# A change to a kernel

A Trainium2 kernel in raw Bass. Each change is traced through the code before it is run; then its result is given, and at the end why.

## The inputs

From the reference program:

~~~python
D_MODEL = 1024
BATCH = 1
SEQ = 256
DEPTH = 2
GRID_W = 64
N_MIXERS = 4
GROUP_WIDTH = D_MODEL // N_MIXERS
HEAD_DIM = 64
Q_BLOCK = 128
EPS = 1e-6
NA_HEADS = GROUP_WIDTH // HEAD_DIM
NA_WIN_ROWS = 8
NA_WIN_COLS = 16
DIFF_HEADS = GROUP_WIDTH // HEAD_DIM
DIFF_QK_DIM = HEAD_DIM // 2
DIFF_V_DIM = HEAD_DIM
GQA_HEADS = GROUP_WIDTH // HEAD_DIM
GQA_KV_HEADS = GQA_HEADS // 2
ROPE_THETA = 10000.0
MLA_HEADS = GROUP_WIDTH // HEAD_DIM
MLA_Q_LORA = GROUP_WIDTH
MLA_KV_LORA = GROUP_WIDTH // 2
MLA_NOPE_DIM = HEAD_DIM
MLA_ROPE_DIM = HEAD_DIM // 2
MLA_V_DIM = HEAD_DIM
D_FF = -(-8 * D_MODEL // (3 * 256)) * 256
IN_SIZES = (
    NA_HEADS * HEAD_DIM, NA_HEADS * HEAD_DIM, NA_HEADS * HEAD_DIM,
    DIFF_HEADS * 2 * DIFF_QK_DIM, DIFF_HEADS * 2 * DIFF_QK_DIM, DIFF_HEADS * DIFF_V_DIM,
    GQA_HEADS * HEAD_DIM, GQA_KV_HEADS * HEAD_DIM, GQA_KV_HEADS * HEAD_DIM,
    MLA_Q_LORA, MLA_KV_LORA, MLA_ROPE_DIM,
)
IN_WIDTH = sum(IN_SIZES)
A_HEADS = 8
TOP_K = 2
def setup_inputs(seed=0):
    out = dict(first_inputs(seed))
    for name, value in second_inputs(seed + 1).items():
        if name != "x":
            out[name + "_2"] = value
    return out
def setup_inputs(seed=0):
    import zlib
    import numpy as np
    out = dict(_drawn_inputs(seed))
    spreads = {}
    factors = {'gqa_q_norm': 4.39,
     'gqa_k_norm': 4.736,
     'mla_q_norm': 3.702,
     'ev_ckv_gain_2': 8.0,
     'ev_sinks_2': 64.0,
     'od_pe_k_2': 22.618,
     'od_pe_v_2': 4.062}
    for name, (base, spread) in spreads.items():
        noise = np.random.default_rng([zlib.crc32(name.encode()), seed]).standard_normal(out[name].shape)
        drawn = base * np.exp(spread * noise) if base else spread * noise
        out[name] = jnp.asarray(drawn.astype(out[name].dtype))
    for name, factor in factors.items():
        out[name] = (out[name] * factor).astype(out[name].dtype)
    return out
~~~

## The kernel

This version passes the check below. Parts that the changes do not touch are left out, as marked.

~~~python
import math
from contextlib import ExitStack, contextmanager
import numpy as np
import concourse.bass as bass
from concourse import mybir
F32 = mybir.dt.float32
U32 = mybir.dt.uint32
I32 = mybir.dt.int32
ALU = mybir.AluOpType
ACT = mybir.ActivationFunctionType
AX = mybir.AxisListType.X
P = 128
D = 1024
S = 256
# ... lines 15 to 36 left out
TILE = 32
FIRST = 3 * TILE
# ... lines 39 to 61 left out
    after = np.where(apart >= 0, f(0), f(NEG))
# ... lines 63 to 79 left out
class Lane:
# ... lines 81 to 98 left out
    def of(self, key, before=False):
        known = self.book["known"].get(key)
        if known is None:
            assert self.book["first"] or key[0] == "done", key
# ... lines 103 to 111 left out
    def own(self):
        sem, value = self.last or (self.landed, 16)
        if self.turn:
            return sem, self.turn[1] * self.book["step"].get((self.turn[0], sem.name), 0) + value
        return sem, value
    def back(self, what, n):
        if n < 0:
            return self.landed, 16
        if self.turn:
            first, last = self.book["span"].get((self.turn[0], what), (0, 0))
            if n < first:
                return self.of((*what, n + last + 1 - first), before=True)
# ... lines 124 to 140 left out
def plan(a):
# ... lines 142 to 145 left out
    def columns(w, width, k=KD, first=0):
        view = w.rearrange("(k p) c -> p k c", p=P)
        out = []
        for c0 in range(first, width, 512):
# ... lines 150 to 158 left out
    def stage(kind, **args):
        stages.append((kind, args))
# ... lines 161 to 166 left out
        groups, late = [], None
# ... lines 168 to 183 left out
    before = norm("pre", vec=a["pre_mix_norm"][0])
    for l in range(DEPTH):
        w_in = a["w_in"][l]
        stage("linear", lhs="hT", k=KD, blocks=columns(w_in, IN_W, first=1536), dst="proj", loose=True,
# ... lines 188 to 197 left out
        stage("linear", lhs="hT", k=KD, blocks=columns(w_in, 1024, first=512), dst="proj", loose=True)
# ... lines 199 to 204 left out
        stage("linear", lhs="hT", k=KD, blocks=columns(w_in, 1536, first=1024), dst="proj", loose=True)
        projected = len(stages) - 1
        preps, units, groups = [], [], []
# ... lines 208 to 213 left out
        groups.append(dict(slots=4, dv=HD, out=[(0, 4, "O", 0)]))
# ... lines 215 to 230 left out
        groups.append(dict(slots=4, dv=HD, out=[(0, 4, "O", 512)]))
# ... lines 232 to 240 left out
        groups.append(dict(slots=4, dv=HD, out=[(0, 4, "O", 768)]))
# ... lines 242 to 246 left out
        before = norm("rms2", vec=a["post_mix_norm"][l], vec2=a["pre_ffn_norm"][l])
# ... lines 248 to 273 left out
        groups = [dict(slots=2, dv=P, out=[(0, 2, "O", 256 * p)]) for p in range(2)]
# ... lines 275 to 290 left out
    preps, units, groups = [], [], []
# ... lines 292 to 303 left out
        groups.append(dict(slots=4, dv=HD, out=[(2 * m, 2, "O", 512 + 256 * m + P * g) for m in range(2)]))
# ... lines 305 to 309 left out
        groups.append(dict(slots=4, dv=HD, out=[(0, 4, "O", 256 * g)]))
# ... lines 311 to 314 left out
    before, _ = cross(0, layer_norm(0, 0, early=True))
    stage("ffn", groups=ffn(a["ff_w_gate_2"][0], a["ff_w_up_2"][0], a["ff_w_down_2"][0], D_FF), loose=True,
          turn=("X", before))
    before = layer_norm(0, 2)
# ... lines 319 to 324 left out
        stage("compress", n=n, w1=w1, w2=w2)
    stage("ended", preps=[dict(src="proj", pieces=[P * (2 * p + m) for m in range(2)], d=P, dst=("hT", 512 * p),
                               scale=HD ** -0.5) for p in range(4)])
    preps = [dict(src="proj", pieces=[1280, 1536], d=P, dst=("N", 1024), scale=1.0)]
    units, groups = [], []
    for p in range(8):
        tiles = [bias("causal", p + 8 * m) for m in range(2)]
        for branch in range(2):
            units.append(dict(needs=[0], group=p, dv=HD, causal=True, jobs=[
                dict(q=("hT", HD * m, HD, 256 * p), k=("N", HD * m, HD, 1024 + 256 * branch),
                     v=("proj", 1408 + 256 * branch + HD * m), slot=2 * m + branch, bias=tiles[m])
                for m in range(2)]))
        groups.append(dict(slots=4, dv=HD, gated=p))
    stage("attend", preps=preps, units=units, sets=groups, turn_at={11: (0, 4, 1), 15: (1, 5, 3)})
    attended = len(stages) - 1
    out(a["od_w_out_2"][0], [0, (2, 6, 5), 4, 1, 5, (3, 7, 7), 2, 6, 3, 7],
        waits={2: ("normed", attended, 5), 3: ("normed", attended, 7)})
    before, attended = cross(1, layer_norm(1, 0, early=True))
    stage("linear", lhs="hT", k=KD, blocks=columns(a["moe_w_router_2"][0], EXPERTS), dst="logits", loose=True,
          turn=("X", before), lead=1)
    stage("route", attended=attended, logits=len(stages) - 1, loose=True)
    per = D_EXP // 512
    flat = [{"w": 512} for _ in range(EXPERTS * per)]
    def gate_up(i):
        e, g = divmod(i, per)
        for key, name in (("gate", "moe_w_gate_2"), ("up", "moe_w_up_2")):
            flat[i][key] = block(a[name][0, e].rearrange("(k p) c -> p k c", p=P)[:, :, 512 * g:512 * g + 512], P, KD, 512)
    def lower(i):
        e, g = divmod(i, per)
        flat[i]["down"] = block(a["moe_w_down_2"][0, e, 512 * g:512 * g + 512, :].rearrange("(k p) c -> p k c", p=P),
                                P, 4, D)
    for q in range(0, len(flat) + 2, 2):
        for i in (q, q + 1):
            if i < len(flat):
                gate_up(i)
            if q:
                lower(i - 2)
    stage("first_slots", groups=flat)
# ... lines 363 to 369 stand in the diff
        if kind == "attend":
            units = args["units"]
            last = {j["bias"]: (n, m) for n, u in enumerate(units) for m, j in enumerate(u["jobs"])}
            for n, u in enumerate(units):
                u["first"] = n == 0 or units[n - 1]["group"] != u["group"]
                u["last"] = n == len(units) - 1 or units[n + 1]["group"] != u["group"]
                for m, j in enumerate(u["jobs"]):
                    j["bias_last"] = last[j["bias"]] == (n, m)
            args["prep_at"] = {}
            for m in range(len(args["preps"])):
                first = min(n for n, u in enumerate(units) if m in u["needs"])
                args["prep_at"].setdefault(max(first - 2, -1), []).append(m)
    return stages, blocks, biases, vectors
def build(nc, a, out, book, cut=None):
    stages, blocks, biases, vectors = plan(a)
    if cut is not None:
        stages = stages[:cut] + [("store_x", {})]
    expert_stages = [s for kind, s in stages if kind == "experts"]
    used_blocks = {b[0] for _, s in stages for b in s.get("blocks", [])}
    for _, s in stages:
        for g in s.get("groups", []):
            for x in (g if isinstance(g, list) else [g]):
                used_blocks |= {x["gate"], x["up"], x["down"]}
        used_blocks |= {s[k] for k in ("uk", "uv", "w1", "w2") if k in s}
    blocks = blocks[:max(used_blocks | {-1}) + 1]
    used_bias = {s["bias"] for _, s in stages if "bias" in s} | {j["bias"] for _, s in stages for u in s.get("units", []) for j in u["jobs"]}
    biases = biases[:max([b for b in used_bias if b is not None], default=-1) + 1]
    vectors = vectors[:max([s[k] for _, s in stages for k in ("vec", "vec2", "gain", "shift") if k in s], default=-1) + 1]
    with ExitStack() as ctx:
        def sb(name, shape, dt=F32):
            return ctx.enter_context(nc.sbuf_tensor(name, shape, dt))
        ps = {(r, n): ctx.enter_context(nc.psum_tensor(f"ps_{r}{n}", [P, 512], F32))
              for r, size in RINGS.items() for n in range(size)}
        book["sems"] = {}
        def sem(name):
            book["sems"][name] = ctx.enter_context(nc.semaphore(name))
            return book["sems"][name]
        a_full, a_free, d_full, d_free, s_full, s_free, x_full, x_free = (
            sem(n) for n in ("a_full", "a_free", "d_full", "d_free", "s_full", "s_free", "x_full", "x_free"))
# ... lines 409 to 419 left out
        dve_order, act_order, pool_order, exped, maxed = (
            sem(n) for n in ("dve_order", "act_order", "pool_order", "exped", "maxed"))
# ... lines 422 to 426 left out
        proj = sb("proj", [P, T, IN_W])
# ... lines 428 to 442 left out
        gate_t = sb("gate_t", [P, T, 48])
# ... lines 444 to 458 left out
        slot_row = window[:, 0:P]
        xs = [buf[:, 0:2 * KD * FIRST].rearrange("p (k s) -> p k s", k=KD) for buf in (
            hT[:, :, :].rearrange("p k s -> p (k s)"), N[:, :, :].rearrange("p t c -> p (t c)"))]
        pick2 = flat[:, 2048:2048 + 2 * T * FIRST].rearrange("p (t e s) -> p t e s", t=T, e=2)
        weigh2 = flat[:, 2560:2560 + 2 * T * FIRST].rearrange("p (t e s) -> p t e s", t=T, e=2)
# ... lines 464 to 466 left out
        gives = PR[0:FIRST, 0].rearrange("p a t s -> p (a t s)").rearrange("p (b e s) -> p b e s", b=2, e=2)
        hid_a = PT[:, 1, 0]
        hid_b = PT[:, 1, 1]
        place = small[:, 16:32].rearrange("p (t e) -> p t e", t=T)
# ... lines 471 to 533 left out
            return ps[r, n % RINGS[r]], n
        def emptied(lane, r, n):
            return lane.back(("free", r), n - RINGS[r])
        def leave(lane, n):
            lane.mark(("done", lane.name, n))
        def skewed(line, t):
            return bass.AP(line_d.tensor, line * P * 512 + 127 + P * (T - 1 - t), [[511, P], [1, S]])
        @block.sync
        def _(sp):
            lane = Lane(book, "sync", x_landed[0])
            for t in range(T):
                sp.dma_start(X[:, t, :], a["x"][0, t * P:(t + 1) * P, :]).then_inc(*lane.tick(x_landed[t], ("x", t), by=16))
                if t == 0:
                    sp.dma_start(vec[:, 0, :], vectors[0].unsqueeze(0).broadcast_to([P, D])).then_inc(
                        *lane.tick(first_vec_landed, ("vec", 0), by=16))
            def load(n, src):
                _, p, k, c = blocks[n]
                dst = slots[0:p, n % SLOTS, 0:k * c].rearrange("p (k c) -> p k c", k=k)
                with nc.allow_non_contiguous_dma(reason="narrow weights"):
                    sp.dma_start(dst, src).then_inc(*lane.tick(slot_landed[n % SLOTS], ("weights", n), by=16))
            for n in range(expert_stages[0]["first"] if expert_stages else len(blocks)):
                if n >= SLOTS:
                    sp.wait_ge(*lane.of(("used", n - SLOTS)))
                load(n, blocks[n][0])
            def expert(e, groups):
                gate, up, down = (w[0, bass.ds(e, 1)].rearrange("e (k p) c -> p (e k) c", p=P) for w in (
                    a["moe_w_gate_2"], a["moe_w_up_2"], a["moe_w_down_2"]))
                order = []
                for g, group in enumerate(groups):
                    c0 = 512 * g
                    order += [(group["gate"], gate[:, :, c0:c0 + 512]), (group["up"], up[:, :, c0:c0 + 512]),
                              (group["down"], down[:, 4 * g:4 * g + 4, :])]
                for n, src in sorted(order, key=lambda x: x[0]):
                    sp.wait_ge(*lane.back(("used",), n - SLOTS))
                    load(n, src)
            for s in expert_stages:
                for n in range(max(s["first"] - SLOTS, 0), s["first"]):
                    sp.wait_ge(*lane.of(("used", n)))
# ... lines 572 to 578 stand in the diff
                with sp.Else():
                    added = {sem.name: count for sem, count in lane.since(start)}
                    for n in range(s["first"] - SLOTS, s["first"]):
                        landed = slot_landed[n % SLOTS]
                        sp.wait_ge(*lane.of(("weights", n)))
                        sp.sem_inc(landed, added[landed.name])
            for t in range(T):
                for c in (0, 512):
                    sp.wait_ge(*lane.of(("last", t, c)))
                    sp.dma_start(out[0, t * P:(t + 1) * P, c:c + 512], X[:, t, c:c + 512]).then_inc(
                        *lane.tick(stored, ("stored",), by=16))
            sp.wait_ge(*lane.own())
        @block.gpsimd
        def _(pool):
            lane = Lane(book, "gpsimd", x_landed[0])
            with nc.allow_non_contiguous_dma(reason="small tables"):
                pool.dma_start(ident[:, :], a["c_ident"]).then_inc(*lane.tick(ident_landed, ("ident",), by=16))
                pool.wait_ge(*lane.of(("weights", 0)))
                for dst, src in ((onehot, a["c_bucket"]), (table, a["rel_table_2"]),
                                 (line_mask, a["c_line"].unsqueeze(0).broadcast_to([16, 2, 512])),
                                 (window[:, :], a["c_window"]),
                                 (rope_t[:, :, :, :, :].rearrange("p t a b c -> p t (a b c)"),
                                  a["c_rope"].rearrange("(t p) a b c -> p t (a b c)", p=P))):
                    pool.dma_start(dst, src).then_inc(*lane.tick(const_landed, ("const",), by=16))
                todo = []
                first_ffn = [kind for kind, _ in stages].index("ffn") if any(k == "ffn" for k, _ in stages) else -1
                for n, (kind, s) in enumerate(stages):
                    if n == first_ffn:
                        todo.append(("lines", n, None))
                    if kind == "small":
                        todo.append(("small", n, s["l"]))
                    if kind == "mem":
                        todo.append(("mem", n, None))
                    if kind == "latent_norm":
                        todo.append(("latent", n, None))
                    if kind == "compress":
                        todo.append(("pe", n, s["n"]))
                    for k in ("vec", "vec2", "gain", "shift"):
# ... lines 617 to 628 left out
                def tables():
                    for l in range(DEPTH):
# ... lines 631 to 633 left out
                        pool.wait_ge(*lane.own())
# ... lines 635 to 637 left out
                        pool.wait_ge(*lane.own())
                        pool.dma_start(table_d[l], padded.unsqueeze(1).broadcast_to([4 * NEAR, GRID_W, P])).then_inc(*lane.tick(table_stored, ("table_stored", l), by=16))
                    pool.wait_ge(*lane.of(("table_stored", DEPTH - 1)))
                for what, n, m in todo:
# ... lines 642 to 663 left out
                    elif what == "index":
                        pool.wait_ge(*lane.of(("done", "vector", stages[n][1]["attended"])))
                        pool.wait_ge(*lane.of(("done", "tensor", stages[n][1]["attended"])))
                        for dst, src in ((small[:, 0:8], spread(a["c_index"][0])), (slot_row, spread(a["c_slot"][0])),
# ... lines 668 to 682 left out
                    else:
# ... lines 684 to 688 left out
                        if kind == "na":
# ... lines 690 to 699 left out
                            pool.wait_ge(*lane.own())
# ... lines 701 to 711 left out
        def _(pe):
# ... lines 713 to 800 left out
            def attend(s, stage_n):
# ... lines 802 to 830 left out
                def values(u):
                    unit = units[u]
                    g, dv = unit["group"], unit["dv"]
                    if unit["first"]:
# ... lines 835 to 925 left out
            def down(group, n_group, pair, accs, first, final, tiles=range(T), ends=True):
                v = slot(group["down"])
                nf = group["w"] // P
                for f in range(nf):
                    if f % 2 == 0:
                        pe.wait_ge(*lane.of(("hidden", pair - (nf - 1) // 2 + f // 2)))
                    for t in tiles:
                        for half in range(2):
                            r, b, n = accs[t][half]
                            start, stop = first and f == 0, final and f == nf - 1
# ... lines 936 to 1050 left out
            def gather(g):
                pe.wait_ge(*lane.of(("picked", 2 * g)))
                for k0 in range(0, KD, 2):
                    b, n = bank(lane, "a")
                    pe.wait_ge(*emptied(lane, "a", n))
                    for k in range(k0, k0 + 2):
                        for t in range(T):
                            last = pe.matmul(b[:, (k - k0) * 2 * FIRST:(k - k0 + 1) * 2 * FIRST], X[:, t, k * P:(k + 1) * P],
                                             pick2[:, t].rearrange("p e s -> p (e s)"), start=(t == 0), stop=(t == T - 1))
                    last.then_inc(*lane.tick(a_full, ("full", "a", n), ("gathered", 2 * g), ("gathered", 2 * g + 1)))
            def turn_weights(g):
                pe.wait_ge(*lane.of(("weighed", g)))
                b, n = bank(lane, "a")
                pe.wait_ge(*emptied(lane, "a", n))
                for e in range(2):
                    for t in range(T):
                        last = pe.transpose(b[0:FIRST, (e * T + t) * P:(e * T + t + 1) * P], weigh2[:, t, e, :], ident[:, :])
                last.then_inc(*lane.tick(a_full, ("full", "a", n), ("weigh_turned", 2 * g), ("weigh_turned", 2 * g + 1)))
            def scatter(m):
                pe.wait_ge(*lane.of(("give", m)))
                pe.wait_ge(*lane.of(("y_e", m)))
                for t in range(T):
                    for half in range(2):
                        b, n = bank(lane, "s")
                        pe.wait_ge(*emptied(lane, "s", n))
                        pe.matmul(b[:, :], gives[:, m // 2 % 2, m % 2, t * P:(t + 1) * P],
                                  y_e[0:FIRST, 512 * half:512 * half + 512], start=True, stop=True).then_inc(
                            *lane.tick(s_full, ("full", "s", n), ("given", m)))
            def first_slots(groups):
                per = len(groups) // EXPERTS
                x_of = [xs[i // per // 2 % 2][:, :, i // per % 2 * FIRST:(i // per % 2 + 1) * FIRST] for i in range(len(groups))]
# ... lines 1082 to 1091 left out
                def down(i):
# ... lines 1093 to 1104 left out
                    for f in (0, 2):
                        first, final = at == 0 and f == 0, at == per - 1 and f == 2
                        for o in range(2):
                            for j, (c, half) in enumerate(((0, 0), (1, 0), (2, 0), (2, 1))):
                                last = pe.matmul(b0[TILE * j:TILE * j + TILE, :], mine(f + o, c),
                                                 v[:, f + o, 512 * half:512 * half + 512], start=(first and o == 0),
# ... lines 1111 to 1113 left out
                        for j, (c, o) in enumerate(((0, 0), (1, 0), (0, 1), (1, 1))):
                            last = pe.matmul(b1[TILE * j:TILE * j + TILE, :], mine(f + o, c), v[:, f + o, 512:1024],
                                             start=first, stop=final)
# ... lines 1117 to 1163 left out
            def expert(groups):
                m = state["pass"]
                state["pass"] += 1
                pe.wait_ge(*lane.of(("picked", m)))
# ... lines 1168 to 1226 left out
            for n, (kind, s) in enumerate(stages):
                ring_at[n] = dict(lane.ring)
                if kind == "lines":
                    pe.wait_ge(*lane.of(("const",)))
                    b, m = bank(lane, "d")
                    pe.wait_ge(*emptied(lane, "d", m))
                    pe.matmul(b[0:16, :], table, onehot, start=True, stop=True).then_inc(*lane.tick(d_full, ("full", "d", m)))
                elif kind in ("turn", "linear", "attend", "ffn", "index_scores", "latent_heads", "compress", "first_slots",
                              "experts", "ended") and not s.get("loose"):
                    pe.wait_ge(*lane.of(("done", "scalar", n - 1)))
                    pe.wait_ge(*lane.of(("done", "vector", n - 1)))
                    pe.wait_ge(*lane.of(("done", "gpsimd", n - 1)))
                for engine, before in s.get("after", []):
                    pe.wait_ge(*lane.of(("done", engine, before)))
                if kind == "turn":
                    turn(s)
                elif kind == "mem":
                    pe.wait_ge(*lane.of(("mem",)))
                    turn(dict(src="O", chunks=KD))
                elif kind == "linear":
                    if s["lhs"] == "memT":
                        pe.wait_ge(*lane.of(("memT",)))
                    linear(s, n)
                elif kind == "out":
                    out(s, n)
                elif kind == "attend":
                    attend(s, n)
                elif kind == "ffn":
                    ffn(s, n)
                elif kind == "index_scores":
                    index_scores(n)
                elif kind == "latent_heads":
                    latent_heads(s, n)
                elif kind == "compress":
                    compress(s, n)
                elif kind == "ended":
                    ended_branch(s, n)
                elif kind == "first_slots":
                    first_slots(s["groups"])
# ... lines 1266 to 1272 stand in the diff
                    with pe.Else():
                        pe.wait_ge(*before)
                        for sem, count in lane.since(start):
                            pe.sem_inc(sem, count)
                elif kind == "route":
                    route()
                leave(lane, n)
        @block.scalar
        def _(act):
            lane = Lane(book, "scalar", x_landed[0])
            state = {"pair": 0, "root": 0, "pass": 0, "e_group": 0}
            def root():
                r = state["root"]
                state["root"] += 1
                act.wait_ge(*lane.of(("variance", r)))
                w = book["width"].get(r, 1)
                act.activation(stat[:, 0:w], stat[:, 0:w], ACT.Sqrt).then_inc(*lane.tick(act_order, ("root", r)))
            def turn(s, *keys):
                dst = named[s["dst"]]
                for k0 in range(0, s["chunks"], 2):
                    b, n = bank(lane, "a")
                    act.wait_ge(*lane.of(("full", "a", n)))
                    w = min(2, s["chunks"] - k0)
                    act.activation(dst[:, k0:k0 + w, :].rearrange("p k s -> p (k s)"), b[:, 0:w * S], ACT.Copy).then_inc(*lane.tick(a_free, ("free", "a", n), *keys))
            def norm_roots(s):
                for _ in range(2 if s["mode"] == "rms2" else 1):
                    root()
            def turn_tile(s, stage_n, t):
                for k0 in (0, 4):
                    b, n = bank(lane, "s")
                    act.wait_ge(*lane.of(("full", "s", n)))
                    act.activation(hT[:, k0:k0 + 4, t * P:(t + 1) * P], b[:, :].rearrange("p (k s) -> p k s", k=4),
                                   ACT.Copy).then_inc(*lane.tick(a_free, ("free", "s", n), ("hT", stage_n, t)))
                norm_s = stages[s["turn"][1]][1]
                if t == 0 and not norm_s["early"]:
                    norm_roots(norm_s)
            def turned_out(chunks, *keys):
# ... lines 1310 to 1407 left out
            def gathered(g):
                for k0 in range(0, KD, 2):
                    b, n = bank(lane, "a")
                    act.wait_ge(*lane.of(("full", "a", n)))
                    act.activation(xs[g % 2][:, k0:k0 + 2, :].rearrange("p k s -> p (k s)"), b[:, 0:4 * FIRST],
                                   ACT.Copy).then_inc(*lane.tick(a_free, ("free", "a", n), ("xg", 2 * g), ("xg", 2 * g + 1)))
            def weights_turned(g):
# ... lines 1415 to 1418 left out
                act.activation(gives[:, g % 2].rearrange("p e s -> p (e s)"), b[0:FIRST, :], ACT.Copy).then_inc(
# ... lines 1420 to 1489 left out
            for n, (kind, s) in enumerate(stages):
                lane.ring.update(ring_at[n])
                if kind in ("turn", "linear", "attend", "ffn", "first_slots", "experts", "index_scores", "latent_heads",
# ... lines 1493 to 1524 left out
                            act.wait_ge(*lane.of(("indexed", h - 2)))
                        plain(SC[:, h % 2, :, 0:S], 512, P, ("relu", h), func=ACT.Relu, scale=HD ** -0.5)
                elif kind == "latent_heads":
                    plain(cT, S)
                    for pair in range(4):
                        if pair >= 2:
                            act.wait_ge(*lane.of(("latent_scored", pair - 2)))
                        plain(QK[0:HD, pair % 2, :, :].rearrange("p a n -> p (a n)"), 512, HD, ("latent_turned", pair))
                        plain(hT[:, 2 * pair:2 * pair + 2, :].rearrange("p k s -> p (k s)"), 512, scale=HD ** -0.5)
                    for t in range(T):
                        plain(VC[:, t, :], 512)
                elif kind == "gates":
                    act.wait_ge(*lane.own())
                    act.activation(gate_t[:, :, :], proj[:, :, 1792:1840], ACT.Exp, scale=-1.0).then_inc(*lane.tick(act_order, ("gate_exp",)))
                elif kind == "compress":
                    plain(QK[0:HD, 0, :, :].rearrange("p a n -> p (a n)"), 512, HD)
                    plain(PET, 32, HD, ("compress_turned", s["n"]))
                    act.wait_ge(*lane.of(("gelu_arg", s["n"])))
                    act.activation(GEL[:, 4, 0:2 * CMP], GEL[:, 3, 0:2 * CMP], ACT.Exp,
                                               scale=-2.0 * math.sqrt(2.0 / math.pi)).then_inc(*lane.tick(act_order, ("gelu_exp", s["n"])))
                    if s["n"] == 0:
                        b, m = bank(lane, "a")
                        act.wait_ge(*lane.of(("full", "a", m)))
                        for g in range(2):
                            act.activation(KC[HD * g:HD * g + HD, CMP * g:CMP * g + CMP],
                                           b[HD * g:HD * g + HD, CMP * g:CMP * g + CMP], ACT.Copy).then_inc(
                                *lane.tick(a_free, ("free", "a", m)))
                elif kind == "ended":
                    for m, item in enumerate(s["preps"]):
                        prepare(item, ("prep", n, m))
                    act.wait_ge(*lane.of(("ended_arg",)))
                    act.activation(cmp_sc, cmp_sc, ACT.Exp).then_inc(*lane.tick(act_order, ("ended_exp",)))
                    plain(PTC.rearrange("p k n -> p (k n)"), 512, 8 * CMP, ("ended_turned",))
                elif kind == "route":
                    act.wait_ge(*lane.of(("route_arg",)))
                    act.activation(route[:, 32:34], route[:, 32:34], ACT.Exp).then_inc(*lane.tick(act_order, ("route_exp",)))
                elif kind == "first_slots":
                    first_slots(s["groups"])
# ... lines 1563 to 1569 stand in the diff
                    with act.Else():
                        act.wait_ge(*before)
                        for sem, count in lane.since(start):
                            act.sem_inc(sem, count)
                leave(lane, n)
        @block.vector
        def _(dve):
            lane = Lane(book, "vector", x_landed[0])
            state = {"pair": 0, "root": 0, "group": 0, "pass": 0, "e_group": 0}
            def do(ins, *keys, sem=dve_order):
                ins.then_inc(*lane.tick(sem, *keys))
                dve.wait_ge(*lane.own())
            def post(ins, *keys, sem=dve_order):
                ins.then_inc(*lane.tick(sem, *keys))
            def start_root(width, source, scale, eps):
                r = state["root"]
                state["root"] += 1
                book["width"][r] = width
                do(dve.tensor_scalar(stat[:, 0:width], source, scale, eps, ALU.mult, ALU.add), ("variance", r))
                return r
            def end_root(width, r):
                dve.wait_ge(*lane.of(("root", r)))
                do(dve.reciprocal(stat[:, 0:width], stat[:, 0:width]))
            def inv_root(width, source, scale, eps):
                end_root(width, start_root(width, source, scale, eps))
            def squares(src, width, scratch):
                for t in range(T):
                    do(dve.tensor_tensor_reduce(scratch[:, t, 0:width], src[:, t, :], src[:, t, :], 1.0, 0.0,
                                                ALU.mult, ALU.add, stat[:, 32 + t:33 + t]))
            def use_vec(m):
                dve.wait_ge(*lane.of(("vec", m)))
                return vec[:, m % VEC_SLOTS, :]
            def norm(s, stage_n):
                mode = s["mode"]
                for t in range(T):
                    x, y = X[:, t, :], N[:, t, :]
                    tile = ("tile", stage_n, t)
                    mu = stat[:, 32:33]
# ... lines 1608 to 1612 left out
                    if mode in ("rms1", "rms2"):
# ... lines 1614 to 1620 left out
                        for (r, b, n), half in zip(accs, halves):
                            post(dve.scalar_tensor_tensor(y[:, half], b[:, :], stat[:, 0:1], w[:, half], ALU.mult, ALU.mult),
                                 ("free", r, n), ("vec_used", s["vec"]), sem=emptying[r])
                        dve.wait_ge(*lane.own())
# ... lines 1625 to 1644 left out
            def last_norm(s):
                g, shift = use_vec(s["gain"]), use_vec(s["shift"])
                dve.wait_ge(*lane.own())
# ... lines 1648 to 1654 left out
                for t in range(T):
                    for c in (0, 512):
                        o, x = O[:, t, c:c + 512], X[:, t, c:c + 512]
                        post(dve.scalar_tensor_tensor(x, o, stat[:, 32 + 2 * t:33 + 2 * t], g[:, c:c + 512],
                                                      ALU.subtract, ALU.mult), ("vec_used", s["gain"]))
                    end_root(1, r)
                    for c in (0, 512):
                        x = X[:, t, c:c + 512]
                        post(dve.scalar_tensor_tensor(x, x, stat[:, 0:1], shift[:, c:c + 512], ALU.mult, ALU.add),
                             ("vec_used", s["shift"]), ("last", t, c))
                    if t == 0:
                        dve.wait_ge(*lane.own())
# ... lines 1667 to 1729 left out
            def attend(s, stage_n):
# ... lines 1731 to 1733 left out
                def maxima(u):
                    unit = units[u]
                    for j, job in enumerate(unit["jobs"]):
                        b, n, r = score_bank[stage_n, u, j]
                        if job["bias"] is None:
                            dve.wait_ge(*lane.of(("full", r, n)))
                            post(dve.tensor_reduce(negmax[:, u % 4, j, :], b[:, :].rearrange("p (t k) -> p t k", t=T),
# ... lines 1741 to 1744 left out
                        if job.get("selected"):
                            for t in range(T):
                                keys = seen(unit, t)
                                ins = dve.tensor_tensor(tile[:, t, 0:keys], tile[:, t, 0:keys], score[:, t, 0:keys],
                                                        ALU.add)
                                post(ins)
                            dve.wait_ge(*lane.own())
                        dve.wait_ge(*lane.of(("full", r, n)))
                        for t in range(T):
# ... lines 1754 to 1758 left out
                            first = small[:, 136 + job["sink"]:137 + job["sink"]] if "sink" in job else 3e38
                            post(dve.tensor_tensor_reduce(got, got, tile[:, t, 0:keys], -1.0, first, ALU.add, ALU.min,
                                                          negmax[:, u % 4, j, t:t + 1]), *done, sem=maxed)
                    if "sink" in unit["jobs"][0]:
                        dve.wait_ge(*lane.own())
                        for j, job in enumerate(unit["jobs"]):
                            post(dve.tensor_scalar(sunk[:, u % 4, j, :], negmax[:, u % 4, j, :],
                                                   small[:, P + job["sink"]:P + job["sink"] + 1], None, ALU.add),
                                 ("sinks", stage_n, u))
                def normed(g):
# ... lines 1769 to 1783 left out
                    if "gated" in group:
                        p = group["gated"]
                        by2 = r.rearrange("p (t m s) -> p t m s", t=T, m=2)
                        gate = gate_t[:, :, :].rearrange("p t (m q b) -> p t m q b", m=2, b=3)[:, :, :, p, 1:3]
# ... lines 1788 to 1798 left out
                    for at, (s0, k, name, c) in enumerate(group["out"]):
                        o = named[name][:, :, c:c + k * dv].rearrange("p t (s c) -> p t s c", c=dv)
                        ins = dve.tensor_tensor(o, got[:, :, s0:s0 + k, :],
                                                by[:, :, s0:s0 + k].unsqueeze(3).broadcast_to([P, T, k, dv]), ALU.mult)
                        done = [("free", "x", n), ("normed", stage_n, g)] if at == len(group["out"]) - 1 else []
                        post(ins, *done, sem=x_free)
                def combine(l):
                    init = 0.8 - 0.6 * math.exp(-0.3 * l)
                    dve.wait_ge(*lane.of(("lambda_exp", l)))
                    dve.wait_ge(*lane.own())
# ... lines 1809 to 1840 left out
            def ended_branch(s):
# ... lines 1842 to 1854 left out
                gate = gate_t[:, :, :].rearrange("p t (m q b) -> p t q m b", m=2, b=3)[:, :, :, :, 0]
# ... lines 1856 to 1859 left out
                for t in range(T):
                    for c in range(2):
# ... lines 1862 to 1865 left out
                        post(dve.tensor_copy(o, b[:, :].rearrange("p (q m c) -> p q m c", q=4, m=2)), ("free", r, n),
                             sem=emptying[r])
            def select(s):
# ... lines 1869 to 1873 left out
                for t in range(T):
# ... lines 1875 to 1883 left out
                    do(dve.tensor_scalar(equal, score[:, t, :], stat[:, 15:16], None, ALU.is_equal))
# ... lines 1885 to 1888 left out
            def compress(s):
# ... lines 1890 to 1902 left out
                if s["n"] == 1:
                    b, n = bank(lane, "d")
                    dve.wait_ge(*lane.of(("full", "d", n)))
                    for t in range(T):
                        got = b[:, 240 * t:240 * t + 240].rearrange("p (n m q) -> p q m n", n=CMP, m=2)
                        late = ended[:, t, :].unsqueeze(1).unsqueeze(1).broadcast_to([P, 8, 2, CMP])
                        post(dve.tensor_tensor(cmp_bias[:, 240 * t:240 * t + 240].rearrange("p (q m n) -> p q m n", q=8, m=2),
# ... lines 1910 to 1928 left out
            def route_tokens(s):
                dve.wait_ge(*lane.of(("index",)))
                top = route[:, 0:16].rearrange("p (t e) -> p t e", t=T)
                where = route[:, 16:32].bitcast(U32).rearrange("p (t e) -> p t e", t=T)
                at = route[:, 40:56].rearrange("p (t e) -> p t e", t=T)
                second = route[:, 56:72].rearrange("p (t e) -> p t e", t=T)
                post(dve.memset(every, 1.0))
                for t in range(T):
                    dve.wait_ge(*lane.of(("lin", s["logits"], 0, t)))
                    do(dve.max(top[:, t, :], logits[:, t, :]))
                    do(dve.max_index(where[:, t, :], top[:, t, :], logits[:, t, :]))
                    do(dve.tensor_copy(at[:, t, :], where[:, t, :]))
                    do(dve.tensor_scalar(chosen[:, t, :], small[:, 0:8], at[:, t, 0:1], None, ALU.is_equal))
                    do(dve.tensor_scalar(second[:, t, :], small[:, 0:8], at[:, t, 1:2], None, ALU.is_equal))
                    do(dve.tensor_tensor(gate_t[:, t, 0:8], chosen[:, t, :], second[:, t, :], ALU.add))
                    do(dve.tensor_copy(gate_t[:, t, 8:16], chosen[:, t, :]))
                    do(dve.tensor_copy(chosen[:, t, :], gate_t[:, t, 0:8]), ("chosen",))
                do(dve.tensor_tensor(route[:, 32:34], top[:, :, 1], top[:, :, 0], ALU.subtract), ("route_arg",))
                do(dve.tensor_scalar(place, chosen, 1024.0, -1024.0, ALU.mult, ALU.add))
                b, n = bank(lane, "d")
                dve.wait_ge(*lane.of(("full", "d", n)))
                do(dve.tensor_tensor(place, place, b[:, 0:16].rearrange("p (t e) -> p t e", t=T), ALU.add))
                picks(0)
                do(dve.tensor_copy(loads[:, 0:EXPERTS], b[:, 16:24]))
                do(dve.tensor_reduce(loads[:, EXPERTS:EXPERTS + 1], b[:, 16:24], AX, ALU.max), ("free", "d", n),
                   ("loads", 0), sem=d_free)
                dve.wait_ge(*lane.of(("route_exp",)))
                do(dve.tensor_scalar(route[:, 34:36], route[:, 32:34], 1.0, None, ALU.add))
                do(dve.reciprocal(route[:, 34:36], route[:, 34:36]))
                do(dve.tensor_tensor(route[:, 36:38], route[:, 32:34], route[:, 34:36], ALU.mult))
                for t in range(T):
                    do(dve.tensor_scalar(second[:, t, :], second[:, t, :], route[:, 36 + t:37 + t], None, ALU.mult))
                    do(dve.scalar_tensor_tensor(gate_t[:, t, 0:8], gate_t[:, t, 8:16], route[:, 34 + t:35 + t],
                                                second[:, t, :], ALU.mult, ALU.add))
                weights(0)
                for t in range(T):
                    post(dve.tensor_scalar(O[:, t, :], X[:, t, :], ALPHA, None, ALU.mult))
            def picks(g):
                if g:
                    dve.wait_ge(*lane.of(("gathered", 2 * g - 1)))
# ... lines 1969 to 1984 stand in the diff
                b, n = bank(lane, "x")
                dve.wait_ge(*lane.of(("full", "x", n)))
                post(dve.tensor_copy(y_e[0:FIRST, 0:512], b[0:FIRST, :]), sem=x_free)
                post(dve.tensor_copy(y_e[64:FIRST, 512:1024], b[FIRST:P, :]), ("free", "x", n), sem=x_free)
                b, n = bank(lane, "x")
                dve.wait_ge(*lane.of(("upper", m)))
                dve.wait_ge(*lane.of(("full", "x", n)))
                post(dve.tensor_tensor(y_e[0:64, 512:1024], upper, b[0:64, :], ALU.add), ("free", "x", n), ("y_e", m),
                     ("summed", m), sem=x_free)
            def gather_out(m):
                for t in range(T):
                    for half in range(2):
                        b, n = bank(lane, "s")
                        dve.wait_ge(*lane.of(("full", "s", n)))
                        y = O[:, t, 512 * half:512 * half + 512]
                        dve.tensor_tensor(y, y, b[:, :], ALU.add).then_inc(
                            *lane.tick(s_free, ("free", "s", n)))
            def first_slots(groups):
                per = len(groups) // EXPERTS
                pairs = len(groups) // 2
                for q in range(pairs + 1):
                    i0, i1 = 2 * q, 2 * q + 1
                    for m in scattered_at(q, per):
                        gather_out(m)
                    for g in gathered_at(q, per):
                        picks(g)
                        weights(g)
                    if q < pairs:
                        if q:
                            dve.wait_ge(*lane.of(("hid_read", q - 1)))
                        b, n = bank(lane, "d")
                        dve.wait_ge(*lane.of(("silu_1", q)))
                        post(dve.tensor_tensor(hidden[96:P, 0, :], gated[96:P, 0, :], b[96:P, :], ALU.mult),
                             ("free", "d", n), sem=d_free)
                        b, n = bank(lane, "d")
                        post(dve.tensor_tensor(hidden[0:64, 0, :], gated[0:64, 0, :], b[0:64, :], ALU.mult),
                             ("free", "d", n), ("hid_a", q), sem=d_free)
                    if ended_at(i0 - 2, per):
                        outcome((i0 - 2) // per)
                    if q < pairs:
                        b, n = bank(lane, "s")
                        dve.wait_ge(*lane.of(("silu_2", q)))
                        post(dve.tensor_tensor(hidden[64:P, 1, :], gated[64:P, 1, :], b[64:P, :], ALU.mult))
                        post(dve.tensor_tensor(hidden[0:32, 1, :], gated[0:32, 1, :], b[0:32, :], ALU.mult),
# ... lines 2029 to 2033 left out
            def expert(groups, start, e):
# ... lines 2035 to 2038 left out
                for t in range(T):
                    at = place[:, t, bass.ds(e, 1)]
                    do(dve.tensor_scalar(pick[:, m % 2, t, :], slot_row, float(start), at, ALU.add, ALU.is_equal))
                    do(dve.tensor_scalar(weigh[:, m % 2, t, :], pick[:, m % 2, t, :], gate_t[:, t, bass.ds(e, 1)],
                                         None, ALU.mult), ("picked", m))
# ... lines 2044 to 2080 left out
            for n, (kind, s) in enumerate(stages):
# ... lines 2082 to 2100 left out
                elif kind == "mla_keys":
                    mla_keys()
                elif kind == "attend":
                    attend(s, n)
                elif kind == "latent_norm":
                    dve.wait_ge(*lane.of(("latent",)))
                    c = proj[:, :, 512:640]
                    squares(c, P, SQ[:, 0])
                    inv_root(T, stat[:, 32:34], 1.0 / P, LN_EPS)
                    for t in range(T):
                        do(dve.scalar_tensor_tensor(c[:, t, :], c[:, t, :], stat[:, t:t + 1], small[:, 0:P],
                                                    ALU.mult, ALU.mult))
                    for t in range(T):
                        do(dve.tensor_copy(O[:, t, 0:512].rearrange("p (q m c) -> p m q c", q=4, m=2),
                                           proj[:, t, 1224:1736].rearrange("p (m q c) -> p m q c", q=4, m=2)))
                    do(dve.tensor_scalar(proj[:, :, 1216:1224], proj[:, :, 1216:1224], 8 ** -0.5, None, ALU.mult))
                elif kind == "index_scores":
                    do(dve.memset(score, 0.0))
                    for h in range(8):
                        dve.wait_ge(*lane.of(("relu", h)))
                        for t in range(T):
                            do(dve.scalar_tensor_tensor(score[:, t, :], SC[:, h % 2, t, 0:S],
                                                        proj[:, t, 1216 + h:1217 + h], score[:, t, :],
                                                        ALU.mult, ALU.add), ("indexed", h))
                elif kind == "select":
                    select(s)
                elif kind == "gates":
                    dve.wait_ge(*lane.of(("gate_exp",)))
                    do(dve.tensor_scalar(gate_t[:, :, :], gate_t[:, :, :], 1.0, None, ALU.add))
                    do(dve.reciprocal(gate_t[:, :, :], gate_t[:, :, :]))
                elif kind == "compress":
                    compress(s)
                elif kind == "ended":
                    ended_branch(s)
                elif kind == "route":
                    route_tokens(s)
                elif kind == "ffn":
                    ffn(s["groups"])
# ... lines 2139 to 2145 stand in the diff
                    with dve.Else():
                        dve.wait_ge(*before)
                        for sem, count in lane.since(start):
                            dve.sem_inc(sem, count)
                leave(lane, n)
def new_book(old=None):
    old = old or {}
    return {"first": not old, "known": old.get("new", {}), "new": {}, "step": old.get("step_new", {}), "step_new": {},
            "span": old.get("span_new", {}), "span_new": {}, "width": old.get("width", {})}
def kernel(**inputs):
    import numpy as _np
    import concourse.bacc as _bacc
    from concourse import mybir as _mybir
    from concourse.bass_utils import run_bass_kernel_spmd as _run
    host = {k: _np.ascontiguousarray(v) for k, v in inputs.items()}
    host.update(shape_constants())
    book = None
    for _ in range(2):
        book = new_book(book)
        nc = _bacc.Bacc("TRN2", target_bir_lowering=False, num_devices=1)
        a = {k: nc.dram_tensor(f"in_{k}", v.shape, _mybir.dt.from_np(v.dtype), kind="ExternalInput").ap()
             for k, v in host.items()}
        out = nc.dram_tensor("out_0", (1, S, D), F32, kind="ExternalOutput").ap()
        build(nc, a, out, book)
    r = _run(nc, [{f"in_{k}": v for k, v in host.items()}], core_ids=[0])
    return r.results[0]["out_0"]
~~~

## The check

Each version is built for the chip and then run in the instruction-level simulator with its race detector on. The run must end, and the outputs must be finite and agree with the reference within bounds. A version can fail by a data race, a semaphore race, a deadlock, NaN or inf, wrong values, a read of memory that it has not written, or a refusal by the build. The simulator fills memory that was never written with NaN and refuses most reads of bytes that still belong to an earlier tile.

## Change 1, to the kernel above

~~~diff
--- before.py
+++ after.py
@@ -363,7 +363,7 @@
     first = len(blocks)
     groups = [ffn(a["moe_w_gate_2"][0, u // 2], a["moe_w_up_2"][0, u // 2], a["moe_w_down_2"][0, u // 2], D_EXP)
               for u in range(2 * BODY)]
-    stage("experts", groups=groups, first=first, starts=(FIRST, FIRST + P))
+    stage("experts", groups=groups, first=first, starts=(32 - P, P))
     stage("last_norm", gain=vector(a["ln_g_2"][1, 2]), shift=vector(a["ln_b_2"][1, 2]))
     stage("store_x")
     for kind, args in stages:
@@ -572,7 +572,7 @@
                 sp.wait_ge(*lane.of(("loads", 0)))
                 start = dict(lane.count)
                 n = sp.value_load(most, min_val=0, max_val=S)
-                with sp.If(n > FIRST):
+                with sp.If(n > 40):
                     with lane.loop(sp, 2) as e:
                         for groups in s["groups"]:
                             expert(e, groups)
@@ -1266,7 +1266,7 @@
                 elif kind == "experts":
                     start, before = dict(lane.count), lane.own()
                     tokens = pe.value_load(most, min_val=0, max_val=S)
-                    with pe.If(tokens > FIRST):
+                    with pe.If(tokens > 40):
                         with lane.loop(pe, 2) as e:
                             for groups in s["groups"]:
                                 expert(groups)
@@ -1563,7 +1563,7 @@
                 elif kind == "experts":
                     start, before = dict(lane.count), lane.own()
                     tokens = act.value_load(most, min_val=0, max_val=S)
-                    with act.If(tokens > FIRST):
+                    with act.If(tokens > 40):
                         with lane.loop(act, 2) as e:
                             for groups in s["groups"]:
                                 expert(groups)
@@ -1969,16 +1969,16 @@
                 for e in range(2):
                     for t in range(T):
                         m = 2 * g + e
-                        post(dve.tensor_scalar(pick2[:, t, e, :], slot_row[:, 0:FIRST], place[:, t, m:m + 1], None,
-                                               ALU.is_equal), ("picked", 2 * g), ("picked", 2 * g + 1))
+                        post(dve.tensor_scalar(pick2[:, t, e, :], slot_row[:, 0:FIRST], 32.0, place[:, t, m:m + 1],
+                                               ALU.add, ALU.is_equal), ("picked", 2 * g), ("picked", 2 * g + 1))
             def weights(g):
                 if g:
                     dve.wait_ge(*lane.of(("weigh_turned", 2 * g - 1)))
                 for e in range(2):
                     for t in range(T):
                         m = 2 * g + e
-                        post(dve.tensor_scalar(weigh2[:, t, e, :], slot_row[:, 0:FIRST], place[:, t, m:m + 1],
-                                               gate_t[:, t, m:m + 1], ALU.is_equal, ALU.mult), ("weighed", g))
+                        post(dve.tensor_scalar(weigh2[:, t, e, :], pick2[:, t, e, :],
+                                               gate_t[:, t, m:m + 1], None, ALU.mult), ("weighed", g))
             def outcome(m):
                 if m:
                     dve.wait_ge(*lane.of(("given", m - 1)))
@@ -2139,7 +2139,7 @@
                 elif kind == "experts":
                     start, before = dict(lane.count), lane.own()
                     tokens = dve.value_load(most, min_val=0, max_val=S)
-                    with dve.If(tokens > FIRST):
+                    with dve.If(tokens > 40):
                         with lane.loop(dve, 2) as e:
                             for first, groups in zip(s["starts"], s["groups"]):
                                 expert(groups, first, e)
~~~

### Trace

1. The hunks in diff order.
- `stage("experts", ... starts=(32 - P, P))`: the two starts of the expert branch go from (96, 224) to (-96, 128).
- `sp.If(n > 40)`: the threshold for the weight loads of the branch goes from 96 to 40.
- `pe.If(tokens > 40)`: the same for TensorE.
- `act.If(tokens > 40)`: the same for ScalarE.
- `picks(g)`: `pick2[:, t, e, :]` now compares `slot_row + 32.0` with `place`. Keys ("picked", 2g) and ("picked", 2g+1) are unchanged.
- `weights(g)`: `weigh2[:, t, e, :]` is now `pick2[:, t, e, :]` times the gate, where before it was computed from `slot_row` and `place`.
- `dve.If(tokens > 40)`: the same threshold for VectorE.

2. Do the slots still cover every token? `place` is chosen*1024 - 1024 plus a running count. A chosen token has a place in 0..255 and an unchosen one stays near -1024..-768. If `slot_row` holds 0..127, the first pass takes columns 0..95 plus 32, so places 32..127. The branch, by `slot_row, float(start), at, ALU.add, ALU.is_equal`, takes -96..31 with start -96 and 128..255 with start 128. The union is 0..255, each place once. The range -96..31 does not reach the unchosen values. If both row and count began at 1, all ranges would shift together and still cover. This closes.

3. Is the branch always taken when places 0..31 hold tokens? There are 256 tokens and TOP_K is 2, so 512 assignments over 8 experts. The `place` view has T=2 by 8 columns, and the mean load is 64. `loads[:, EXPERTS]` is the maximum over experts, hence at least 64, above 40. The branch is taken for any input. If it had not been, places 0..31 would be lost, but that case cannot occur.

4. Do the four engines agree on the branch? sync, TensorE, ScalarE and VectorE all load `most` and all compare with 40. The Else arms credit `lane.since(start)` only when not taken. The four thresholds match, so no engine enters alone. The expert bodies are largely left out; what they do with `first` is visible only in the pick line above, where -96.0 is an ordinary fp32 immediate.

5. Operand legality. The new pick has one SBUF tensor, one immediate and one `[P, 1]` pointer scalar, the same form as in `expert`. The new weigh has one tensor, a pointer scalar `gate_t[:, t, m:m + 1]`, `None` and `ALU.mult`, the same form as the second instruction of `expert`. `pick2` covers `flat` 2048..2431 (2*2*96 = 384) and `weigh2` covers 2560..2943, so the output does not overlap the input. Values are exact: 0 or 1 times a gate equals the former product.

6. The moved read: `weigh2` now reads `pick2`. Who writes it, and what orders the read after the write? The writers are the four `post(dve.tensor_scalar(pick2[...]` instructions of `picks(g)`. `post` is `ins.then_inc(*lane.tick(sem, *keys))` with no wait, unlike `do`, which adds `dve.wait_ge(*lane.own())`.

7. Trip g=0. In `route_tokens`, `picks(0)` is followed by `do(dve.tensor_copy(loads[:, 0:EXPERTS], b[:, 16:24]))`. That ticks `dve_order` and waits for its own value, which counts the four earlier posts on `dve_order`. Several more `do` calls stand before `weights(0)`. For g=0 the read is ordered.

8. Trip g=1, and likewise 2 and 3, in `first_slots`:
`for g in gathered_at(q, per): picks(g); weights(g)`.
The VectorE queue for g=1 is: wait ("gathered", 1); four posts writing pick2 for (e,t) = (0,0), (0,1), (1,0), (1,1); then in `weights`, wait ("weigh_turned", 1); then four posts reading pick2 in the same order. Let the `dve_order` count before the picks be V. The picks bring it to V+4 on completion. No instruction between them waits on `dve_order` at V+1..V+4.

9. Could the wait ("weigh_turned", 2g-1) imply the picks indirectly? Its increment comes from `turn_weights(g-1)` on TensorE, which waits for ("weighed", g-1) and for a free "a" bank. Neither needs ("picked", 2g). It would cover the picks only if TensorE issued `gather(g)`, which waits on ("picked", 2g), before `turn_weights(g-1)`. The call sites are left out. The printed body of `turn_weights(g-1)` depends only on the previous pair, so nothing printed supplies the link.

10. Does queue order alone suffice? The Trainium skill's VectorE page ("VectorE: DVE Perf Modes") states that the drain between ops does not make a same-engine read-after-write safe, and that a semaphore is needed by the compiler's account. It also reports that one intervening VectorE op removed the staleness on silicon, and each read here stands four instructions after its write. That measurement makes stale bytes on the chip unlikely; it is not an ordering edge for a race detector that follows semaphores.

11. How does the surrounding code treat such pairs at a distance? In `maxima`, posts write `negmax` for all jobs, and `dve.wait_ge(*lane.own())` precedes the `sunk` reads, though several posts may separate them. In `expert`, the pick is a `do` and the weigh reads it afterwards. The old `weights` read only `slot_row`, `place` and `gate_t`, all settled by earlier `do` calls or DMA waits, and so needed no wait after `picks(g)`. The edit removed that independence and added no wait.

12. Other hazards. Write-after-read on `pick2`: `picks(g+1)` follows `weights(g)` by whole rounds with intervening waits such as ("hid_read", q-1) and ("silu_1", q). TensorE only reads `pick2` in `gather`, so a second reader does no harm. `weigh2` keeps its guard ("weigh_turned", 2g-1).

13. Weighing. Coverage, thresholds and operand forms hold, and values would be right if the writes land first. The fault met first is the unordered write and read of `pick2` within VectorE at g=1, present on every schedule because no semaphore joins them in the printed lines. It stands in `first_slots`, ahead of the expert branch, whose partly unseen body is a lesser risk. The forecast is a data race report on `pick2`. The remaining doubt is the unseen TensorE order of `gather` and `turn_weights`.

Verdict before the run: it fails with a data race (chance of passing: 17 in 100).

### Result

The version failed with a data race.

~~~text
RaceCondition: Single-core race (core 0)
READ(proj) without proper synchronization with prior op WRITE(proj) which is DVE instruction #1018, but this READ is only synchronized with DVE instructions through #1012.
Prior Instruction I-16092 : DVE TensorScalarPtr wait:S[a_full]>=285 out=[dt.float32@proj_set+2048:[[4928, 128], [1, 96]]] in=[dt.float32@window_set:[[256, 128], [1, 96]], 32, dt.float32@small_set+18:[[704, 128], [1, 1]]] op0=AluOpType.add reverse0=False op1=AluOpType.is_equal reverse1=False apply_transpose=False is_tensor_scalar_addr=False is_scalar_tensor_tensor=False is_tensor_tensor_scan=False negate_second_output=False  update:S[dve_order]++1
Current Instruction I-16097 : DVE TensorScalarPtr wait:S[a_full]>=286 out=[dt.float32@proj_set+2560:[[4928, 128], [1, 96]]] in=[dt.float32@proj_set+2048:[[4928, 128], [1, 96]], dt.float32@gate_t_set+2:[[96, 128], [1, 1]]] op0=AluOpType.mult reverse0=False op1=AluOpType.bypass reverse1=False apply_transpose=False is_tensor_scalar_addr=False is_scalar_tensor_tensor=False is_tensor_tensor_scan=False negate_second_output=False  update:S[dve_order]++1
~~~

## Trying a fix

Step 8 found it: write #1018 (I-16092) is the g=1 `picks` post into `proj_set+2048`. I-16097 in `weights` reads it, synchronized only through #1012; its `a_full` wait counts TensorE. A wait on `lane.own()` before the reads covers all four posts; `expert` already uses `do`.

~~~diff
--- before.py
+++ after.py
@@ -1975,4 +1975,5 @@
                 if g:
                     dve.wait_ge(*lane.of(("weigh_turned", 2 * g - 1)))
+                dve.wait_ge(*lane.own())
                 for e in range(2):
                     for t in range(T):
~~~

The last tick before the reads is the fourth pick post on `dve_order`, so the wait orders every `pick2` write before them, for each g. It waits only on VectorE itself and adds no increment, so no count moves and no cycle forms. The remaining risk is the expert branch, now always taken with start -96, whose body is partly left out and may hide a second fault. A pass is still likelier. Chance of passing: 85 in 100.

The patched version passed the check.

The pass confirms that the added wait closes the race, and that coverage and the 40-token threshold hold for the check's inputs; the patched version was not run on a chip. It cures the fault and keeps the whole change. At g=0 the last tick before the reads is that of a `do` in `route_tokens`, not of the fourth pick post as the try says for each g. There the wait adds nothing, since the `do` calls already cover the picks. The end of `picks(g)` would serve as well.

## Why change 1 failed

A VectorE read of what an earlier VectorE instruction wrote needs a wait or an explicit drain that covers the write; the message shows this read synchronized only through #1012, short of the write #1018. Before the change, `weights(g)` read only `slot_row`, `place` and `gate_t`, settled by earlier waits, so the bare `post` calls in `picks(g)` needed none after them. The change made `weights(g)` read `pick2`, and at g=1 no wait that covers those posts stands between the write and the read.

On a chip, the Trainium skill's VectorE page says the drain alone does not make such a read safe, but one intervening VectorE op removed the staleness it measured. Three stand between each write and its read here, so likely only the checker objects (not run on a chip).

The trace in hindsight. The forecast was right; steps 6 and 8 decided it, and both hold.

Step 9 rested on left-out call sites, as it said. The message settles it: the weighs wait for `a_full` 286, the count right after the 285 that `gather(0)` supplies, so `turn_weights(0)` did not cover the new picks.

The doubts about slot coverage and the 40-token threshold (steps 2 and 3) are settled for this check by the patched version's pass. It keeps both, and adds only the wait.

To carry over. When a VectorE instruction is changed to read what an earlier VectorE instruction wrote, find the wait or explicit drain that covers that write on every call path. A first call ordered by unrelated `do` waits says nothing about calls where only `post` stands between.
